# A change to a kernel

A Trainium2 kernel in Tile. Each change is traced through the code before it is run; then its result is given, and at the end why.

## The inputs

From the reference program:

~~~python
D_MODEL = 1024
BATCH = 1
SEQ = 256
DEPTH = 2
D_MIX = D_MODEL
HEAD_DIM = 64
RWKV_WIDTH = D_MIX // 2
RWKV_HEADS = RWKV_WIDTH // HEAD_DIM
MOBA_WIDTH = D_MIX - RWKV_WIDTH
MOBA_HEADS = MOBA_WIDTH // HEAD_DIM
DECAY_LORA = 64
ICLR_LORA = 64
GATE_LORA = 128
RWKV_PROJ = 3 * RWKV_WIDTH + DECAY_LORA + ICLR_LORA + GATE_LORA
MOBA_PROJ = 3 * MOBA_WIDTH
D_PROJ = RWKV_PROJ + MOBA_PROJ
LNX_EPS = 64e-5
MOBA_BLOCK = 256
MOBA_TOPK = 3
MOBA_Q_CHUNK = 16
REL_BUCKETS = 32
REL_MAX_DISTANCE = 1024
MEM_LEN = 256
XATTN_HEADS = 4
XATTN_HEAD_DIM = D_MODEL // XATTN_HEADS
D_FF = ((8 * D_MODEL // 3 + 127) // 128) * 128
FFN_RES_WEIGHT = 0.5
NORM_EPS = 1e-6
kernel_name = "hybrid_rwkv7_moba_macaron"
_drawn_inputs = setup_inputs
def setup_inputs(seed: int = 0) -> dict:
    key = jax.random.key(seed)
    ks = iter(jax.random.split(key, 40))
    f32 = jnp.float32
    def nrm(shape, scale):
        return scale * jax.random.normal(next(ks), shape, f32)
    def dense(fan_in, fan_out):
        return nrm((DEPTH, fan_in, fan_out), fan_in ** -0.5)
    def gain(n):
        return 1.0 + nrm((DEPTH, n), 0.02)
    W = RWKV_WIDTH
    return {
        "x": nrm((BATCH, SEQ, D_MODEL), 1.0),
        "mem": nrm((BATCH, MEM_LEN, D_MODEL), 1.0),
        "rel_bias": nrm((MOBA_HEADS, REL_BUCKETS), 0.5),
        "final_norm_g": 1.0 + nrm((D_MODEL,), 0.02),
        "ffn1_norm_g": gain(D_MODEL),
        "ffn1_w_in": dense(D_MODEL, 2 * D_FF),
        "ffn1_w_out": dense(D_FF, D_MODEL),
        "mix_norm_g": gain(D_MODEL),
        "w_mix_in": dense(D_MODEL, D_PROJ),
        "w_mix_out": dense(D_MIX, D_MODEL),
        "rwkv_mu": jax.random.uniform(next(ks), (DEPTH, RWKV_PROJ), f32),
        "rwkv_w0": jnp.linspace(-6.0, -1.0, W, dtype=f32)[None, :] + nrm((DEPTH, W), 0.1),
        "rwkv_w_up": nrm((DEPTH, DECAY_LORA, W), 0.5 * DECAY_LORA ** -0.5),
        "rwkv_a0": nrm((DEPTH, W), 0.1),
        "rwkv_a_up": dense(ICLR_LORA, W),
        "rwkv_g_up": dense(GATE_LORA, W),
        "rwkv_k_k": 0.85 + nrm((DEPTH, W), 0.02),
        "rwkv_k_a": 1.0 + nrm((DEPTH, W), 0.02),
        "rwkv_r_k": nrm((DEPTH, RWKV_HEADS, HEAD_DIM), 0.1),
        "rwkv_ln_g": gain(W),
        "rwkv_ln_b": nrm((DEPTH, W), 0.02),
        "xattn_norm_g": gain(D_MODEL),
        "mem_norm_g": gain(D_MODEL),
        "xattn_w_q": dense(D_MODEL, D_MODEL),
        "xattn_w_kv": dense(D_MODEL, 2 * D_MODEL),
        "xattn_w_o": dense(D_MODEL, D_MODEL),
        "ffn2_norm_g": gain(D_MODEL),
        "ffn2_w_in": dense(D_MODEL, 2 * D_FF),
        "ffn2_w_out": dense(D_FF, D_MODEL),
    }
def setup_inputs(seed=0):
    import zlib
    import numpy as np
    out = dict(_drawn_inputs(seed))
    spreads = {}
    factors = {'final_norm_g': 3.007,
     'ffn1_norm_g': 4.018,
     'rwkv_w_up': 2.992,
     'rwkv_a0': 2.693,
     'rwkv_k_k': 8.0,
     'rwkv_k_a': 4.998,
     'rwkv_ln_g': 5.605,
     'rwkv_ln_b': 5.243,
     'xattn_norm_g': 8.0,
     'mem_norm_g': 8.0,
     'ffn2_norm_g': 5.361}
    for name, (base, spread) in spreads.items():
        noise = np.random.default_rng([zlib.crc32(name.encode()), seed]).standard_normal(out[name].shape)
        drawn = base * np.exp(spread * noise) if base else spread * noise
        out[name] = jnp.asarray(drawn.astype(out[name].dtype))
    for name, factor in factors.items():
        out[name] = (out[name] * factor).astype(out[name].dtype)
    return out
~~~

## The kernel

This version passes the check below. Parts that the changes do not touch are left out, as marked.

~~~python
import math
from itertools import islice
from contextlib import ExitStack, nullcontext
import concourse.bass as bass
import concourse.tile as tile
from concourse import mybir
FT = mybir.dt.float32
FR = mybir.dt.float32r
I32 = mybir.dt.int32
AF = mybir.ActivationFunctionType
OP = mybir.AluOpType
AX = mybir.AxisListType
D = 1024
S = 256
L = 2
DFF = 2816
NB = DFF // 256
KT = D // 128
CH = 64
NCH = S // CH
NORM_EPS = 1e-6
LNX_EPS = 64e-5
DECAY_C = math.exp(-0.5)
NEG = -1e30
XA, XBB, XY = 1.3, 0.0, 1.2
XI, XM, XC, XG = 1.0, 2.6, 1.2, 1.0
SQ = 3
AF_, AO = (7, 5), (3, 3)
HN, HM = 2, ("square", "scaled")
CU = {"b": 1, "ffn": 1, "out": 1, "tail": 2, "a": 2, "q": 2, "qk": 1, "v": 1, "w": 1}
RS = -0.5 * (3.0 / 8.0) ** 3
WB = 5
HEAP = {"e": 14, "xn": 4, "kv": 2, "sv": 2, "mo": 6, "ym": 2}
SMALL = {"k1": 6, "k2": 4, "k3": 2, "k4": 6, "n16": 4, "n1": 6, "nr": 4}
BANKS = {"acc": 4, "tr": 2, "pm": 2}
G_FFN1, G_MIX, G_XA, G_MEM, G_FFN2 = 0, 8, 16, 24, 32
P_MU, P_W0, P_A0, P_KK, P_KA, P_RK, P_LNG, P_LNB = 40, 54, 58, 62, 66, 70, 74, 78
NPAR = 82
C_ID, C_MB, C_MK, C_BO, C_IND, C_SCAN, C_EYE, C_PAR = 0, 128, 256, 384, 512, 514, 770, 1026
NCON = 1028
def body(tc, ctx, I, out):
    nc = tc.nc
    cons = ctx.enter_context(tc.tile_pool(name="cons", bufs=1))
    wp = ctx.enter_context(tc.tile_pool(name="wp", bufs=1))
    hp = ctx.enter_context(tc.tile_pool(name="hp", bufs=1))
    sp = ctx.enter_context(tc.tile_pool(name="sp", bufs=1))
    ps = ctx.enter_context(tc.tile_pool(name="ps", bufs=1, space=bass.MemoryType.PSUM))
    dr = ctx.enter_context(tc.tile_pool(name="dr", bufs=1, space=bass.MemoryType.DRAM))
    V = nc.vector
    A = nc.scalar
    count = [0]
    loads = []
    marks, hold = {}, []
    def nm(p):
        count[0] += 1
        return f"{p}{count[0]}"
    def H(shape, dt=FT, name="h", tag="e"):
        return hp.tile(shape, dt, name=nm(name), tag=tag, bufs=HEAP[tag])
    def SM(shape, dt=FT, name="s", tag="sm"):
        return sp.tile(shape, dt, name=nm(name), tag=tag, bufs=SMALL.get(tag, 8))
    def BANK(tag):
        return ps.tile([128, 512], FT, name=nm(tag), tag=tag, bufs=BANKS[tag])
    def tt(out_, a, b, op):
        return V.tensor_tensor(out=out_, in0=a, in1=b, op=op)
    def stt(out_, a, s, b, op0, op1):
        V.scalar_tensor_tensor(out_, a, s, b, op0=op0, op1=op1)
    def copy(out_, in_, **k):
        return A.activation(out_, in_, AF.Copy, **k)
    def split(hi, lo, src):
        c = copy(hi, src)
        tt(lo, src, hi.bitcast(FT), OP.subtract)
        return c.ins
    def in_two(z):
        return z[:, 0:256], z[:, 256:512]
    def after(ins):
        return tc.issue_after(ins[0]) if ins else nullcontext()
    def mm(o, a, b, start=True, stop=True):
        nc.tensor.matmul(o, a, b, start=start, stop=stop, skip_group_check=True)
    def mm3(o, a, b, first, last):
        mm(o, a[0], b[0], first, False)
        mm(o, a[0], b[1], False, False)
        mm(o, a[1], b[0], False, last)
    def load(src, cuts, heap=False):
        raw = wp.tile([128, 2048], FT, name=nm("raw"), tag="raw", bufs=2)
        loads.append(nc.sync.dma_start(raw, src).ins)
        halves, pieces = [], []
        for i in range(2):
            if heap:
                hi, lo = (H([128, 1024], FR, "wb") for _ in range(2))
            else:
                hi, lo = (wp.tile([128, 1024], FR, name=nm(t), tag=t, bufs=WB) for t in ("whi", "wlo"))
# ... lines 92 to 97 left out
    def unit(src, cuts, heap=False, behind=()):
        halves, pieces = preload.pop() if preload else load(src, cuts, heap)
        with ExitStack() as st:
            if hold and hold.pop():
                for m in HM:
                    st.enter_context(tc.issue_after(marks[m]))
            for i, z in enumerate(pieces):
                with after(behind if 2 * i >= len(pieces) else []):
                    split(*z)
        return halves
# ... lines 108 to 111 left out
        def square():
            if n == 1:
                stt(t, r, v, r, OP.mult, OP.mult)
            else:
                tt(t, r, r, OP.mult)
                tt(t, t, v, OP.mult)
# ... lines 118 to 123 left out
    x = [cons.tile([128, D], FT, name=f"x{t}") for t in range(2)]
    con = cons.tile([128, NCON], FT, name="con")
    par = cons.tile([128, L, NPAR], FT, name="par")
    nc.scalar.dma_start(par[:, 0, 0:8], I["params"][:, 0, 0:8])
    ident = con[:, C_ID:C_ID + 128]
    omu = cons.tile([128, L, 14], FT, name="omu")
    aux = cons.tile([128, L, 12], FT, name="aux")
    def aux_params():
        with tc.issue_after(loads[-1]):
            nc.sync.dma_start(con[:, 128:NCON], I["consts"][:, 128:NCON])
            nc.sync.dma_start(par[:, 0, 8:NPAR], I["params"][:, 0, 8:NPAR])
            nc.sync.dma_start(par[:, 1, :], I["params"][:, 1, :])
        V.tensor_scalar(omu, par[:, :, P_MU:P_MU + 14], -1.0, 1.0, op0=OP.mult, op1=OP.add)
        V.tensor_scalar(aux[:, :, 0:4], par[:, :, P_KK:P_KK + 4], -RS, None, op0=OP.mult)
        V.tensor_scalar(aux[:, :, 4:8], par[:, :, P_KA:P_KA + 4], -1.0, None, op0=OP.mult)
        V.tensor_scalar(aux[:, :, 8:12], par[:, :, P_LNG:P_LNG + 4], RS, None, op0=OP.mult)
    def norm_rows(xt):
        ss = SM([128, 2], name="ss", tag="n2")
        for n in range(2):
            junk = SM([128, 512], name="junk", tag="k2")
            marks["square"] = A.activation(junk, xt[:, n * 512:(n + 1) * 512], AF.Square, scale=1.0 / 32.0,
                                           accum_out=ss[:, n:n + 1]).ins
        v = SM([128, 1], name="v", tag="n1")
        V.tensor_scalar(v, ss[:, 0:1], ss[:, 1:2], NORM_EPS, op0=OP.add, op1=OP.add)
        return rsqrt(v, 1, "n1")
    def spread(rs):
        p = BANK("tr")
        for t, r in enumerate(rs):
            rb = SM([128, 128], name="rb", tag="k1")
            V.tensor_scalar(rb, r.to_broadcast([128, 128]), RS, None, op0=OP.mult)
            nc.tensor.transpose(p[:, t * 128:(t + 1) * 128], rb, ident)
        rT = H([128, S], name="rT", tag="mo")
        copy(rT, p[:, 0:S])
        return rT
    def norm_T(xt, t, put):
        r = norm_rows(xt)
        for n in range(2):
            xs = SM([128, 512], name="xs", tag="k2")
            marks["scaled"] = V.tensor_scalar(xs, xt[:, n * 512:(n + 1) * 512], r, RS, op0=OP.mult,
                                              op1=OP.mult).ins
            p = BANK("tr").rearrange("p (k t) -> p k t", k=4)
            for k in range(4):
                nc.tensor.transpose(p[:, k, :], xs[:, k * 128:(k + 1) * 128], ident)
            put(n, p)
    def XT(tag="xn"):
        return [H([128, 2, 2, S], FR, "xt", tag) for _ in range(4)]
    def tok(xT, k, t):
        return tuple(xT[k // 2][:, k % 2, i, t * 128:(t + 1) * 128] for i in range(2))
    def feat(xT, k):
        return tuple(xT[k // 2][:, k % 2, i, :] for i in range(2))
    def put_pair(xT, j, src):
        split(xT[j][:, :, 0, :], xT[j][:, :, 1, :], src)
    def normed(g):
# ... lines 177 to 181 left out
            def put(n, p):
                for k in range(4):
                    kk = 4 * n + k
                    hi, lo = tok(xT, kk, t)
                    with after(last[-1:]):
                        c = copy(hi, p[:, k, :], scale=g[:, kk:kk + 1]).ins
                    stt(lo, p[:, k, :], g[:, kk:kk + 1], hi.bitcast(FT), OP.mult, OP.subtract)
                    if pieces:
                        with after([c]):
                            last.append(split(*pieces[kk]))
# ... lines 192 to 194 left out
    def proj_b(xT, ws):
        ws = [tuple(a.rearrange("p (k n) -> p k n", k=2) for a in h) for h in ws]
        acc = []
        for t in range(2):
            acc.append(BANK("acc"))
            for k in range(KT):
                mm3(acc[t], tok(xT, k, t), tuple(a[:, k % 2, :] for a in ws[k // 2]),
                    k == 0, k == KT - 1)
            yield acc[t]
    ready = []
    def ahead(src, u):
        if u == 0:
            ready.clear()
        ready.extend(unit(src[u], CU["b"], True))
    def col_a(acc, xT, w):
        w = tuple(a.rearrange("p (k m) -> p k m", k=KT) for a in w)
        for k in range(KT):
            mm3(acc, tuple(a[:, k, :] for a in w), feat(xT, k), k == 0, k == KT - 1)
    def proj_a(xT, src, cuts):
        acc = BANK("acc").rearrange("p (c t) -> p c t", c=2)
        for c, w in enumerate(unit(src, cuts)):
            col_a(acc[:, c, :], xT, w)
        return acc
    def proj_out(lhs, src, nk, scale, post, following=None, split_tail=False):
        acc = [[BANK("acc") for _ in range(2)] for _ in range(2)]
        nu = nk // 2
        def do(w, k, t, n):
            mm3(acc[t][n], lhs(k, t), tuple(a[:, n * 512:(n + 1) * 512] for a in w),
                k == 0, k == nk - 1)
# ... lines 224 to 252 left out
    def run(gen):
        for _ in gen:
            pass
    def ffn(xT, w_in, w_out, post, following, early=None, first=None, scale=None):
        early = early or {}
        hT = [None] * (DFF // 256)
        def put_h(j, i, p):
            if hT[j] is None:
                hT[j] = H([128, 2, 2, S], FR, "hT")
            split(hT[j][:, i, 0, :], hT[j][:, i, 1, :], p)
# ... lines 263 to 271 left out
        for j in range(2, DFF // 128):
            sums = []
            for half_ in unit(w_in[j], CU["ffn"]):
                w = tuple(a.rearrange("p (k m) -> p k m", k=KT) for a in half_)
                acc = BANK("acc")
                for k in range(KT):
                    mm(acc, w[0][:, k, :], xT[k // 2][:, k % 2].rearrange("p i t -> p (i t)"),
                       k == 0, False)
                    mm(acc[:, 0:S], w[1][:, k, :], feat(xT, k)[0], False, k == KT - 1)
                z = SM([128, S], name="z", tag="k1")
                copy(z, acc[:, S:2 * S])
                tt(z, acc[:, 0:S], z, OP.add)
                if scale and not sums:
                    tt(z, z, scale[1], OP.mult)
                sums.append(z)
            A.activation(sums[0], sums[0], AF.Silu)
            tt(sums[0], sums[0], sums[1], OP.mult)
            put_h(j // 2, j % 2, sums[0])
            for f in early.get(j, ()):
                f()
        run(proj_out(lambda k, t: tok(hT, k, t), w_out, DFF // 128, scale[2] if scale else [0.5] * 2,
                     post, following))
    mems = []
    def mem_tokens():
        for t in range(2):
            mems.append(H([128, D], name="mem"))
            with tc.issue_after(loads[-1]):
                nc.sync.dma_start(mems[t], I["mem"][t])
        for n in range(2):
            mems.append(H([128, 4, S], name="memT"))
            with tc.issue_after(loads[-1]):
                nc.sync.dma_start(mems[2 + n], I["memt"][:, 4 * n:4 * n + 4, :])
    def mem_norm():
        rT = spread([norm_rows(mems[t]) for t in range(2)])
        for n in range(2):
            m = mems[2 + n]
            nc.gpsimd.tensor_tensor(out=m, in0=m, in1=rT[:, None, :].to_broadcast([128, 4, S]), op=OP.mult)
            for l in range(L):
                o = H([128, 4, S], name="memG")
                for k in range(4):
                    c = G_MEM + 4 * n + k
                    nc.gpsimd.tensor_scalar(o[:, k, :], m[:, k, :], par[:, l, c:c + 1], None, op0=OP.mult)
                nc.gpsimd.dma_start(scr_mem[l, n], o.rearrange("p c t -> p (c t)"))
    def mem_load(l):
        m = [H([128, 4, S], name="memT", tag="sv") for _ in range(2)]
        for n in range(2):
            nc.gpsimd.dma_start(m[n].rearrange("p c t -> p (c t)"), scr_mem[l, n])
        return m
    def mem_operand(m):
        mT = XT()
        for j in range(4):
            src = m[j // 2][:, 2 * (j % 2):2 * (j % 2) + 2, :]
            copy(mT[j][:, :, 0, :], src)
            marks["memory" if j else "first"] = tt(mT[j][:, :, 1, :], src, mT[j][:, :, 0, :].bitcast(FT), OP.subtract).ins
        return mT
    def xattn(l, xT, kTf, vx, post, following):
        v, vgen = vx
        kT = XT("e")
        for j in range(4):
            put_pair(kT, j, kTf[j // 2][:, 2 * (j % 2):2 * (j % 2) + 2, :])
        qT = XT("e")
        oT = [None] * 4
        P_ = {}
        def scores(h):
            put_pair(qT, h, proj_a(xT, I["w_q"][l, h], CU["q"]))
            s = BANK("pm").rearrange("p (t m) -> p t m", t=2)
            for t in range(2):
                for k in range(2):
                    mm3(s[:, t, :], tok(qT, 2 * h + k, t), feat(kT, 2 * h + k), k == 0, k == 1)
            m = SM([128, 2], name="m", tag="n2")
            V.tensor_reduce(m, s, axis=AX.X, op=OP.max)
            V.tensor_scalar(m, m, -1.0 / 16.0, None, op0=OP.mult)
            e = SM([128, 2, S], name="e", tag="k2")
            z = SM([128, 2], name="z", tag="n2")
            for t in range(2):
                A.activation(e[:, t, :], s[:, t, :], AF.Exp, bias=m[:, t:t + 1], scale=1.0 / 16.0,
                             accum_out=z[:, t:t + 1])
            V.reciprocal(z, z)
# ... lines 350 to 352 left out
        def mixv(h):
            e = P_[h]
            p = BANK("tr").rearrange("p (k t) -> p k t", k=2)
            for t in range(2):
                for k in range(2):
                    nc.tensor.transpose(p[:, k, t * 128:(t + 1) * 128],
                                        e[:, t, k * 128:(k + 1) * 128], ident)
            pT = tuple(SM([128, 2, S], FR, name="pT", tag="k2") for _ in range(2))
            split(pT[0], pT[1], p)
            o = BANK("pm").rearrange("p (c t) -> p c t", c=2)
            for c in range(2):
                for k in range(2):
                    c0 = (h % 2) * 256 + c * 128
                    mm3(o[:, c, :], tuple(v[h // 2][k][:, i, c0:c0 + 128] for i in range(2)),
                        tuple(a[:, k, :] for a in pT), k == 0, k == 1)
            oT[h] = H([128, 2, 2, S], FR, "oT", "xn")
            put_pair(oT, h, o)
        vgen()
        for h in range(4):
            scores(h)
            if h:
                mixv(h - 1)
        og = proj_out(lambda k, t: tok(oT, k, t), I["w_o"][l], KT, None, post, following)
        next(og)
        mixv(3)
        run(og)
    scr_t = dr.tile([8, 384], FT, name="scr_t")
    scr_b = dr.tile([128, 8 * 384], FT, name="scr_b")
    table = []
    def bias_load():
        oh = SM([32, S], name="oh", tag="k2")
        rel = SM([32, 8], name="rel", tag="n16")
        table.extend((rel, oh))
        with tc.issue_after(loads[-1]):
            nc.sync.dma_start(oh, I["onehot"])
            nc.sync.dma_start(rel, I["rel_t"])
    def moba_bias():
        rel, oh = table
        u = SM([8, 384], name="u", tag="k2")
        V.memset(u[:, 256:384], NEG)
        p = BANK("pm")
        mm(p[0:8, 0:S], rel, oh)
        copy(u[:, 0:S], p[0:8, 0:S], scale=8.0)
        nc.gpsimd.dma_start(scr_t, u)
        t = scr_t[:, :]
        nc.gpsimd.dma_start(scr_b, bass.AP(tensor=t.tensor, offset=t.offset, ap=[[0, 128], [1, 8 * 384]]))
    def moba(qT, kT, v, yT):
        scr = scr_b[:, :]
        cols = (slice(0, 128), slice(128, 384))
        probs, pTs = {}, {}
        def load_bias(p):
            if p < 4:
                bias[p] = SM([128, 2, S], name="bp", tag="k3")
                nc.gpsimd.dma_start(bias[p], bass.AP(
                    tensor=scr.tensor, offset=scr.offset + 2 * p * 384 + 127,
                    ap=[[8 * 384 - 1, 128], [384, 2], [1, S]]))
# ... lines 409 to 433 left out
        def turned(p):
            lg = probs.pop(p)
            q = [BANK("acc")[:, 0:384].rearrange("p (k t) -> p k t", k=3) for _ in range(2)]
            for e in range(2):
                for k in range(3):
                    nc.tensor.transpose(q[e][:, k, :], lg[e][:, k * 128:(k + 1) * 128], ident)
            pT = [SM([128, 3, 128], name="mpT", tag="k4") for _ in range(2)]
            for e in range(2):
                copy(pT[1 - e], q[1 - e])
            pTs[p] = pT
        def values(p):
            pT = pTs.pop(p)
            o = BANK("acc")
            for t in range(2):
                for k in range(t + 1):
                    for e in range(2):
                        h = 2 * p + e
                        mm(o[half(e), t * 128:(t + 1) * 128], v[k][:, h * 64:h * 64 + 64],
                           pT[e][:, t + k, :], k == 0, k == t)
            split(yT[0][:, p, :], yT[1][:, p, :], o[:, 0:S])
# ... lines 454 to 463 left out
    scr_mem = dr.tile([L, 2, 128, D], FT, name="scr_mem")
    UA = cons.tile([128, 16, 32], FT, name="UA")
    nc.gpsimd.memset(UA, 0.0)
    def half(e):
        return slice(e * 64, e * 64 + 64)
    def rwkv(l, xT, yT):
        P = lambda c, p: par[:, l, c + p:c + p + 1]
        X = lambda c, p: aux[:, l, c + p:c + p + 1]
        f2 = lambda z: z.rearrange("p c t -> p (c t)")
        ch = lambda z: z.rearrange("p c (n t) -> p c n t", n=NCH)
        ups = H([128, 1024], name="ups")
        nc.gpsimd.dma_start(ups, I["ups"][l])
        def shifted(u, dst):
            acc = proj_a(xT, I["w_mixa"][l, u], CU["a"])
            for c in range(2):
                ct = 2 * u + c
                copy(dst[:, c, :], acc[:, c, :], scale=omu[:, l, ct:ct + 1])
                stt(dst[:, c, 1:S], acc[:, c, 0:S - 1], P(P_MU, ct), dst[:, c, 1:S], OP.mult, OP.add)
        wa = SM([128, 2, S], name="wa", tag="k2")
        shifted(0, wa)
        A.activation(wa[0:64, 0, :], wa[0:64, 0, :], AF.Tanh)
        A.activation(wa[:, 1, :], wa[:, 1, :], AF.Sigmoid)
        k, r, v = (H([128, 4, S], name="rkv") for _ in range(3))
        shifted(1, k[:, 0:2])
        sg, a, g, G1 = (H([128, 4, S], name=n) for n in ("sg", "a", "g", "G1"))
        low = [[BANK(tag).rearrange("p (c t) -> p c t", c=2) for _ in range(2)] for tag in ("pm", "tr")]
        for p in range(4):
            for which in range(2):
                rr = half(which)
                mm(low[p // 2][which][:, p % 2, :], ups[rr, p * 128:(p + 1) * 128], wa[rr, 0, :])
        for p in range(4):
            for which in range(2):
                A.activation((sg, a)[which][:, p, :], low[p // 2][which][:, p % 2, :], AF.Sigmoid,
                             bias=P((P_W0, P_A0)[which], p))
        for j in range(2):
            ac = BANK("acc").rearrange("p (c t) -> p c t", c=2)
            for c in range(2):
                p = 2 * j + c
                mm(ac[:, c, :], ups[:, 512 + p * 128:512 + (p + 1) * 128], wa[:, 1, :])
            for c in range(2):
                V.tensor_scalar(G1[:, 2 * j + c, :], ac[:, c, :], X(8, 2 * j + c), None, op0=OP.mult)
            copy(g[:, 2 * j:2 * j + 2, :], ac)
        shifted(2, k[:, 2:4])
        kk = H([128, 4, S], name="kk")
        sq = H([128, 4, S], name="sq")
        for p in range(4):
            V.tensor_scalar(kk[:, p, :], k[:, p, :], X(0, p), None, op0=OP.mult)
        A.activation(sq, kk, AF.Square, scale=1.0 / RS)
        Lc = H([128, 4, S], name="Lc")
        for p in range(4):
            V.tensor_tensor_scan(Lc[:, p, :], con[:, C_SCAN:C_SCAN + S], sg[:, p, :], 0.0,
                                 op0=OP.mult, op1=OP.add)
        G = H([128, 4, NCH, 65], name="G")
        nc.gpsimd.memset(G[:, :, :, 0:1], 1.0)
        A.activation(G[:, :, :, 1:65], ch(Lc), AF.Exp, scale=-DECAY_C)
        Gi = H([128, 4, S], name="Gi")
        A.activation(Gi, Lc, AF.Exp, scale=DECAY_C)
        shifted(3, r[:, 0:2])
        pn = BANK("pm")
        for t in range(2):
            for p in range(4):
                mm(pn[:, t * 8 + 2 * p:t * 8 + 2 * p + 2], sq[:, p, t * 128:(t + 1) * 128],
                   con[:, C_IND:C_IND + 2])
        nv = SM([128, 16], name="nv", tag="n16")
        V.tensor_scalar(nv, pn[:, 0:16], 1e-24, None, op0=OP.max)
        rn = rsqrt(nv, 16, "n16")
        rb = H([128, 16, 64], name="rb")
        V.tensor_copy(rb, rn[:, :, None].to_broadcast([128, 16, 64]))
        km = H([128, 4, S], name="km")
        for p in range(4):
            A.activation(km[:, p, :], a[:, p, :], AF.Identity, bias=X(4, p), scale=P(P_KA, p))
        stt(f2(km), f2(km), 1.0, f2(k), OP.add, OP.mult)
        shifted(4, r[:, 2:4])
        for j in range(2):
            nb = BANK("tr").rearrange("p (c t) -> p c t", c=2)
            for c in range(2):
                for t in range(2):
                    s0 = t * 8 + 2 * (2 * j + c)
                    nc.tensor.transpose(nb[:, c, t * 128:(t + 1) * 128], rb[:, s0:s0 + 2, :], ident)
            tt(kk[:, 2 * j:2 * j + 2, :], nb, kk[:, 2 * j:2 * j + 2, :], OP.mult)
        stt(f2(a), f2(a), -1.0, f2(kk), OP.mult, OP.mult)
        shifted(5, v[:, 0:2])
        shifted(6, v[:, 2:4])
        pv = lambda z, cp: ch(z)[:, :, 2 * cp:2 * cp + 2, :].rearrange("p c n t -> p n c t")
        uc = lambda e: slice(e * 64, e * 64 + 64)
        dc = lambda e: slice((1 - e) * 64, (1 - e) * 64 + 64)
        BK = [H([128, 2, 4, 128], name="BK") for _ in range(2)]
        for cp in range(2):
            tt(BK[cp][:, :, :, 0:64], pv(a, cp), pv(Gi, cp), OP.mult)
            tt(BK[cp][:, :, :, 64:128], pv(km, cp), pv(Gi, cp), OP.mult)
        BV = km
        for p in range(4):
            stt(BV[:, p, :], r[:, p, :], P(P_RK, p), km[:, p, :], OP.mult, OP.mult)
        ZL = [[None, None] for _ in range(2)]
        for cp in range(2):
            Gp = lambda i: G[:, :, 2 * cp:2 * cp + 2, i:i + 64]
            two = lambda z: ch(z)[:, :, 2 * cp:2 * cp + 2, :]
            tt(two(kk), two(kk), Gp(0), OP.mult)
            tt(two(r), two(r), Gp(1), OP.mult)
            for e in range(2):
                hs = half(e)
                ZL[e][cp] = H([128, 2, 4, 128], name="ZL")
                copy(ZL[e][cp][hs, :, :, uc(e)], pv(kk, cp)[hs])
                copy(ZL[e][cp][hs, :, :, dc(e)], pv(r, cp)[hs])
        yield XA
        yield XBB
        XB = [H([128, 2, 4, 128], name="XB") for _ in range(2)]
        BT = [H([128, 2, 4, 128], name="BT") for _ in range(2)]
        quads = [slice(32 * b, 32 * b + 32) for b in range(4)]
        UD = SM([128, 16, 4, 4, 2], name="UD", tag="k2")
        for c in range(NCH):
            cp, cc = divmod(c, 2)
            pxs = [BANK(("pm", "tr")[cc]).rearrange("p (c t) -> p c t", c=4) for _ in range(2)]
            for p in range(4):
                for e in range(2):
                    hs = half(e)
                    for i in range(2):
                        mm(pxs[i][half(e ^ i), p, :], BK[cp][hs, cc, p, half(i)], ZL[e][cp][hs, cc, p, :])
            tt(XB[cp][:, cc], pxs[0], con[:, None, C_MB:C_MB + 128].to_broadcast([128, 4, 128]), OP.mult)
            for e in range(2):
                ho = half(1 - e)
                tt(ZL[e][cp][ho, cc], pxs[1][ho], con[ho, None, C_MK:C_MK + 128].to_broadcast([64, 4, 128]),
                   OP.mult)
            yield 2 * XY
            if cc:
                for b in range(4):
                    c0 = (b // 2) * 64 + (b % 2) * 32
                    z = XB[cp][quads[b], :, :, c0:c0 + 32]
                    copy(UD[quads[b], :, 2 * cp:2 * cp + 2].rearrange("p i n c b -> p (n c) b i"),
                         z.rearrange("p n c (b i) -> p (n c) b i", b=2))
                    r16 = slice(32 * b, 32 * b + 16)
                    nc.gpsimd.tensor_copy(UA[r16, cp * 8:cp * 8 + 8, 16:32],
                                          z[0:16, :, :, 16:32].rearrange("p n c t -> p (n c) t"))
        yield None
        UT = SM([128, 16, 2, 16], name="UT", tag="k2")
        V.transpose(UT.rearrange("p i b j -> p (i b j)"), UD.rearrange("p i n c b -> p (i n c b)"))
        both = SM([128, 512], name="both", tag="k2")
        ub, mb = (z.rearrange("p (a b) -> p a b", a=16) for z in in_two(both))
        ud, md = (z.rearrange("p (x r) -> p x r", x=2)[:, :, c:c + 128].rearrange(
# ... lines 603 to 605 left out
        V.tensor_scalar(ubT, UT[:, :, 0, :], par2[0], None, op0=OP.mult)
        stt(ubT, UT[:, :, 1, :], par2[1], ubT, OP.mult, OP.add)
        nc.gpsimd.tensor_copy(mb, con[:, C_EYE:C_EYE + 256].rearrange("p (a b) -> p a b", a=16))
        for c in range(NCH):
            cp, cc = divmod(c, 2)
            pb = BANK(("tr", "pm")[cc]).rearrange("p (c t) -> p c t", c=4)
            for p in range(4):
                nc.tensor.transpose(pb[:, p, :], BK[cp][:, cc, p, :], ident)
            copy(BT[cp][:, cc, :, 0:64], pb[:, :, 0:64])
            for e in range(2):
                copy(BT[cp][half(1 - e), cc, :, 64:128], pb[half(e), :, 64:128])
        for i in range(6, -1, -1):
            n = 7 - i
# ... lines 619 to 626 left out
            yield 2 * XI
        lo, hi = slice(0, 8), slice(8, 16)
        pr = SM([128, 8, 8, 8], name="pr", tag="k2")
        um2 = SM([128, 8, 8], name="um2", tag="k1")
        tt(pr, mb[:, hi, None, hi].to_broadcast([128, 8, 8, 8]),
           ub[:, None, lo, hi].to_broadcast([128, 8, 8, 8]), OP.mult)
        V.tensor_reduce(um2, pr, axis=AX.X, op=OP.add)
        yield 2 * XI
        pr = SM([128, 8, 8, 8], name="pr", tag="k2")
        tt(pr, um2[:, :, None, :].to_broadcast([128, 8, 8, 8]),
           mb[:, lo, lo].rearrange("p l c -> p c l")[:, None, :, :].to_broadcast([128, 8, 8, 8]), OP.mult)
        V.tensor_reduce(mb[:, hi, lo], pr, axis=AX.X, op=OP.add)
        M, W2 = (SM([128, 16, 32], name=n, tag="k2") for n in ("M", "W2"))
        for z, zz in ((mb.rearrange("p a b -> p b a"), M), (mb, W2)):
            ex = SM([128, 16, 2, 16], name="ex", tag="k2")
            for b in range(2):
                V.tensor_scalar(ex[:, :, b, :], z, par2[b], None, op0=OP.mult)
            marks["inverse"] = V.transpose(zz.rearrange("p n (b i) -> p i n b", b=2), ex.rearrange("p i b j -> p (i b j)")).ins
        W = H([128, 16, 64], name="W")
        for e in range(2):
            nc.gpsimd.memset(W[e * 64 + 32:e * 64 + 64, :, 0:32], 0.0)
        SV = []
        pvt = []
        def values(c):
            if c >= NCH:
                return
            sv = H([128, 4, 2, 2, 64], name="SV", tag="sv")
            t, f = divmod(c, 2)
            if f == 0:
                pvt[:] = [BANK("tr").rearrange("p (c t) -> p c t", c=4)]
                for p in range(4):
                    nc.tensor.transpose(pvt[0][:, p, :], v[:, p, t * 128:(t + 1) * 128], ident)
            for e in range(2):
                copy(sv[half(1 - e), :, e, :, :],
                     pvt[0][half(f), :, None, e * 64:e * 64 + 64].to_broadcast([64, 4, 2, 64]))
            SV.append(sv)
        values(0)
        for e in range(2):
            nc.gpsimd.memset(SV[0][half(e), :, e, 0, :], 0.0)
        hq = [slice(e * 64, e * 64 + 32) for e in range(2)]
        hr = [slice(e * 64 + 32, e * 64 + 64) for e in range(2)]
        def inverse(cp):
            ix = slice(cp * 8, cp * 8 + 8)
            at = lambda i: cp * 8 + i
            T1, TB = (SM([128, 8, 32], name=n, tag="k1") for n in ("T1", "TB"))
            p1 = BANK("tr")[:, 0:256].rearrange("p (c t) -> p c t", c=8)
            for i in range(8):
                for q in quads:
                    mm(p1[q, i, :], UA[q, at(i), :], M[q, at(i), :])
            copy(T1, p1)
            yield XM
            p2, p3 = (z.rearrange("p (c t) -> p c t", c=8) for z in in_two(BANK("tr")))
            for i in range(8):
                for q in hq:
                    mm(p3[q, i, :], W2[q, at(i), :], T1[q, i, :])
            for i in range(8):
                for q in quads:
                    mm(p2[q, i, :], T1[q, i, :], W2[q, at(i), :])
            for q in hq:
                tt(M[q, ix, :], p3[q], M[q, ix, :], OP.add)
            tt(W2[:, ix, :], p2, W2[:, ix, :], OP.add)
            yield XM
            p4 = BANK("tr")[:, 0:256].rearrange("p (c t) -> p c t", c=8)
            for i in range(8):
                for e in range(2):
                    mm(p4[hr[e], i, :], XB[cp][hq[e], i // 4, i % 4, e * 64 + 32:e * 64 + 64],
                       M[hq[e], at(i), :])
            for e in range(2):
                copy(TB[hr[e]], p4[hr[e]])
                copy(W[hq[e], ix, 0:32], W2[hq[e], ix, :])
                copy(W[hr[e], ix, 32:64], W2[hr[e], ix, :])
            yield XM
            p5 = BANK("tr")[:, 0:256].rearrange("p (c t) -> p c t", c=8)
            for i in range(8):
                for e in range(2):
                    mm(p5[hq[e], i, :], TB[hr[e], i, :], W2[hr[e], at(i), :])
            for e in range(2):
                copy(W[hq[e], ix, 32:64], p5[hq[e]])
            yield XM
        levels = inverse(0)
        yield next(levels)
        values(1)
        yield from levels
        second = inverse(1)
        for j in range(2):
            pb = BANK("pm").rearrange("p (c t) -> p c t", c=2)
            for c in range(2):
                mm(pb[:, c, :], con[:, C_BO:C_BO + 128], BV[:, 2 * j + c, :])
            tt(BV[:, 2 * j:2 * j + 2, :], pb, v[:, 2 * j:2 * j + 2, :], OP.mult)
        for p in range(4):
            stt(BV[:, p, :], BV[:, p, :], P(P_LNB, p), g[:, p, :], OP.add, OP.mult)
        ys = []
        def chunk(c):
            cp, cc = divmod(c, 2)
            pz = BANK("pm").rearrange("p (c e t) -> p c e t", c=4, e=2)
            sv = SV[c]
            def from_state(part):
                for p in range(4):
                    for e in range(2):
                        o = half(e ^ part)
                        mm(pz[o, p, part, :], ZL[e][cp][:, cc, p, o], sv[:, p, e, 0, :], part == 0 and p == 0,
                           False)
            from_state(0)
            R = SM([128, 4, 64], name="R", tag="k1")
            V.tensor_copy(R, pz[:, :, 0, :])
            if c:
                values(c + 1)
            yield XC
            pa = BANK("pm").rearrange("p (s c t) -> p s c t", s=2, c=4)
            for p in range(4):
                for e in range(2):
                    mm(pa[half(e), 0, p, :], W[half(e), c * 4 + p, :], R[half(e), p, :])
            copy(sv[half(0), :, 0, 1, :], pa[half(0), 0])
            V.tensor_copy(sv[half(1), :, 1, 1, :], pa[half(1), 0])
            yield XC
            from_state(1)
            if c < NCH - 1:
                for p in range(4):
                    for e in range(2):
                        mm(pa[half(e), 1, p, :], BT[cp][:, cc, p, half(e)], sv[:, p, e, 1, :])
                ge = G[:, :, c, 64:65].to_broadcast([128, 4, 64])
                st = SM([128, 4, 64], name="st", tag="k1") if c else None
                for e in range(2):
                    hs = half(e)
                    src = pa[hs, 1]
                    if c:
                        tt(st[hs], src, sv[hs, :, e, 0, :], OP.add)
                        src = st[hs]
                    tt(SV[c + 1][hs, :, e, 0, :], src, ge[hs], OP.mult)
                yield XC
            for p in range(4):
                for e in range(2):
                    mm(pz[half(1 - e), p, 1, :], XB[cp][half(e), cc, p, dc(e)], sv[half(e), p, e, 1, :],
                       False, True)
            if cc == 0:
                ys[:] = [SM([128, 2, 4, 64], name="y", tag="k2")]
            y = ys[0]
            copy(y[:, cc], pz[:, :, 1, :])
            if cc == 0:
                return
            y = y.rearrange("p n c t -> p (n c) t")
            mu = SM([128, 8], name="mu", tag="n8")
            V.tensor_reduce(mu, y, axis=AX.X, op=OP.add, negate=True)
            V.tensor_scalar(mu, mu, 1.0 / 64.0, None, op0=OP.mult)
            tt(y, y, mu[:, :, None].to_broadcast([128, 8, 64]), OP.add)
            y2 = SM([128, 8, 64], name="y2", tag="k2")
            A.activation(y2, y, AF.Square, scale=0.125)
            va = SM([128, 8], name="va", tag="n8")
            V.tensor_reduce(va, y2, axis=AX.X, op=OP.add)
            V.tensor_scalar(va, va, LNX_EPS, None, op0=OP.add)
            rv = rsqrt(va, 8, "n8")
            yield XG
            tt(y, y, rv[:, :, None].to_broadcast([128, 8, 64]), OP.mult)
            yf = SM([128, 4, 128], name="yf", tag="k2")
            for i in range(2):
                py = BANK("tr").rearrange("p (c t) -> p c t", c=4)
                for p in range(4):
                    nc.tensor.transpose(py[0:64, p, :], y[:, i * 4 + p, :], ident)
                for e in range(2):
                    hs = half(e)
                    tt(yf[hs, :, i * 64:i * 64 + 64], py[0:64, :, half(1 - e)],
                       G1[hs, :, (2 * cp + i) * 64:(2 * cp + i) * 64 + 64], OP.mult)
            tt(yf, yf, BV[:, :, cp * 128:cp * 128 + 128], OP.add)
            split(yT[cp][0], yT[cp][1], yf)
        for c in range(NCH):
            for w in chunk(c):
                if c < 2:
                    next(second, None)
                    w *= 2
                yield w
    def mix(l, xT, post):
        mv = [H([128, 512], name="mv", tag="mo") for _ in range(2)]
        for t, acc in enumerate(proj_b(xT, ready)):
            copy(mv[t], acc)
        ym = (H([128, 4, S], FR, "yh", "ym"), H([128, 4, S], FR, "yl", "ym"))
        yr = [[H([128, 4, 128], FR, "yr", "mo") for _ in range(2)] for _ in range(2)]
        kT = []
        v = []
        def v_block(mT, n):
            v.append([H([128, 2, 512], FR, "v") for _ in range(2)])
            acc = [BANK(("acc", "pm")[n]) for _ in range(2)]
            for u in range(2):
                for i, w in enumerate(unit(I["w_v"][l, 2 * n + u], CU["vw"[n]],
                                          behind=() if n or u else [marks["first"]])):
                    w = tuple(a.rearrange("p (k n) -> p k n", k=2) for a in w)
                    for t in range(2):
                        for j in range(2):
                            k = 4 * u + 2 * i + j
                            mm3(acc[t], tok(mT, k, t), tuple(a[:, j, :] for a in w), k == 0, k == KT - 1)
                    yield 2.6
            for t in range(2):
                split(v[n][t][:, 0, :], v[n][t][:, 1, :], acc[t])
        def lhs(k, t):
            if k < 4:
                return tuple(a[:, k, t * 128:(t + 1) * 128] for a in ym)
            return tuple(a[:, k - 4, :] for a in yr[t])
        og = proj_out(lhs, I["w_mixo"][l], KT, None, post, split_tail=True)
        def pieces(xT, src, dst):
            acc = BANK("acc").rearrange("p (c t) -> p c t", c=2)
            for c, w in enumerate(unit(src, CU["qk"])):
                col_a(acc[:, c, :], xT, w)
                if c:
                    copy(dst, acc)
                yield 2.6
        q, k = ([H([128, 2, S], name="mqk", tag="mo") for _ in range(2)] for _ in range(2))
        memT = mem_load(l)
        att = moba(q, k, mv, ym)
        next(att)
        def early():
            for j in range(2):
                for i, z in enumerate((q, k)):
                    yield from pieces(xT, I["w_mixa"][l, 7 + 2 * i + j], z[j])
        def late(mT):
            kT.extend(H([128, 4, S], name="kT", tag="kv") for _ in range(2))
            for u in range(4):
                yield from pieces(mT, I["w_k"][l, u], kT[u // 2][:, 2 * (u % 2):2 * (u % 2) + 2, :])
        def others(mT):
            yield from v_block(mT, 0)
            ks = late(mT)
            yield from islice(ks, 5)
            for i, w in enumerate(att):
                yield w
                if i % 4 == 1:
                    yield from islice(ks, 1)
            yield from ks
            for _ in islice(og, 2):
                yield 5.2
        fill = early()
        due = 0.0
        for w in rwkv(l, xT, yr):
            if w is None:
                run(fill)
                mT = mem_operand(memT)
                fill = others(mT)
                due = 0.0
            else:
                due += w
                while due > 0:
                    due -= next(fill, 1e9)
        run(fill)
        run(og)
        return kT, (v, lambda: run(v_block(mT, 1)))
    norms = [(l, g) for l in range(L) for g in (G_FFN1, G_MIX, G_XA, G_FFN2)]
    ops = [normed(par[:, l, g:g + 8]) for l, g in norms]
    def last(t):
        r = norm_rows(x[t])
        o = H([128, D], name="o")
        for n in range(2):
            s = slice(n * 512, (n + 1) * 512)
            tt(o[:, s], x[t][:, s], gf[:, s], OP.mult)
        for n in range(2):
            s = slice(n * 512, (n + 1) * 512)
            if n:
                copy(o[:, s], o[:, s], scale=r)
            else:
                V.tensor_scalar(o[:, s], o[:, s], r, None, op0=OP.mult)
# ... lines 883 to 885 left out
    def start():
        warm, lut = (SM([128, 128], name=n, tag="k3") for n in ("warm", "lut"))
        V.memset(warm, 0.0)
        nc.gpsimd.memset(lut[:, 0:1], 0.0)
        A.activation(lut[:, 0:1], lut[:, 0:1], AF.Silu)
        pw = BANK("pm")
        for _ in range(8):
            mm(pw[:, 0:128], warm, warm)
        g = par[:, 0, G_FFN1:G_FFN1 + 8]
        xr = [H([128, 4, S], name="xr", tag="ym") for _ in range(2)]
        raw = [wp.tile([128, 2048], FT, name=nm("raw"), tag="raw", bufs=2) for _ in range(2)]
        for a, b in ((0, 1), (1, 2), (2, 4), (4, 6), (6, 8)):
            i = a // 4
            nc.sync.dma_start(xr[i][:, a - 4 * i:b - 4 * i, :], I["xt"][:, a:b, :])
            c = slice((a - 4 * i) * 512, (b - 4 * i) * 512)
            nc.sync.dma_start(raw[i][:, c], I["w_f1i"][0, i][:, c])
        nc.sync.dma_start(x[0], I["x"][0])
        nc.scalar.dma_start(con[:, C_ID:C_ID + 128], I["consts"][:, C_ID:C_ID + 128])
        acc = [BANK("acc") for _ in range(2)]
        for k in range(KT):
            if k % 2 == 0:
                w = [wp.tile([128, 2, 512], FR, name=nm(t), tag=t, bufs=WB) for t in ("whi", "wlo")]
# ... lines 908 to 926 left out
    first, scale = start()
# ... lines 928 to 934 left out
        kT, vx = mix(l, xT[1], post[1])
# ... lines 936 to 958 left out
def _onehot(np):
    n = np.arange(255, -1, -1)
    nf = np.maximum(n, 1).astype(np.float32)
    large = 16 + (np.log(nf / np.float32(16)) / np.float32(math.log(64.0)) * np.float32(16)).astype(np.int32)
    b = np.where(n < 16, n, np.minimum(large, 31))
    return (np.arange(32)[:, None] == b[None, :]).astype(np.float32)
def _layout(np, z):
    z = {k: np.asarray(v) for k, v in z.items()}
    def k_rows(w, kt, n):
        l, k, _ = w.shape
        return np.ascontiguousarray(
            w.reshape(l, k // (128 * kt), kt, 128, n).transpose(0, 1, 3, 2, 4)).reshape(l, -1, 128, kt * n)
    def col_pairs(w):
        l, _, n = w.shape
        return np.ascontiguousarray(
            w.reshape(l, KT, 128, n // 256, 2, 128).transpose(0, 3, 2, 4, 1, 5)).reshape(l, n // 256, 128, 2048)
    def blocks(w):
        l, _, n = w.shape
        w = w.reshape(l, 2, 4, 128, n // 512, 512).transpose(0, 4, 1, 3, 2, 5)
        return np.ascontiguousarray(w).reshape(l, n // 256, 128, 2048)
    def gate_up(w):
        g, u = w[:, :, :DFF], w[:, :, DFF:]
        first = blocks(np.concatenate([g[:, :, :256], u[:, :, :256]], 2))
        rest = np.stack([g[:, :, 256:].reshape(L, D, -1, 128), u[:, :, 256:].reshape(L, D, -1, 128)], 3)
        return np.concatenate([first, col_pairs(rest.reshape(L, D, -1))], 1)
    wi = z["w_mix_in"]
    W = 512
# ... lines 986 to 991 left out
    def cols(a):
        return a.reshape(L, -1, 128).transpose(0, 2, 1)
    mu = z["rwkv_mu"]
    mu = np.concatenate([mu[:, 3 * W:], mu[:, W:2 * W], mu[:, 0:W], mu[:, 2 * W:3 * W]], 1)
# ... lines 996 to 1023 left out
def kernel(**inputs):
# ... lines 1025 to 1029 left out
    I = {k[3:-5]: nc.dram_tensor(k, a.shape, mybir.dt.from_np(a.dtype), kind="ExternalInput").ap()
         for k, a in arrays.items()}
    out = nc.dram_tensor("out_0_dram", (1, S, D), FT, kind="ExternalOutput").ap()
# ... lines 1033 to 1038 left out
~~~

## The check

Each version is built for the chip and then run in the instruction-level simulator with its race detector on. The run must end, and the outputs must be finite and agree with the reference within bounds. A version can fail by a data race, a semaphore race, a deadlock, NaN or inf, wrong values, a read of memory that it has not written, or a refusal by the build. The simulator fills memory that was never written with NaN and refuses most reads of bytes that still belong to an earlier tile. Tile gives a tile its slot at its first write; tiles of one tag take their slots in the order in which the code first writes them, while other ready work may be reordered; a deadlock over slots is found when the kernel is built.

## Change 1, to the kernel above

~~~diff
--- before.py
+++ after.py
@@ -679,13 +679,16 @@
             for i in range(8):
                 for q in hq:
                     mm(p3[q, i, :], W2[q, at(i), :], T1[q, i, :])
+            for q in hq:
+                tt(M[q, ix, :], p3[q], M[q, ix, :], OP.add)
+            yield XM / 2
             for i in range(8):
                 for q in quads:
                     mm(p2[q, i, :], T1[q, i, :], W2[q, at(i), :])
-            for q in hq:
-                tt(M[q, ix, :], p3[q], M[q, ix, :], OP.add)
-            tt(W2[:, ix, :], p2, W2[:, ix, :], OP.add)
-            yield XM
+            for z, c in ((hr, slice(32, 64)), (hq, slice(0, 32))):
+                for q in z:
+                    tt(W[q, ix, c], p2[q], W2[q, ix, :], OP.add)
+            yield XM / 2
             p4 = BANK("tr")[:, 0:256].rearrange("p (c t) -> p c t", c=8)
             for i in range(8):
                 for e in range(2):
@@ -693,21 +696,17 @@
                        M[hq[e], at(i), :])
             for e in range(2):
                 copy(TB[hr[e]], p4[hr[e]])
-                copy(W[hq[e], ix, 0:32], W2[hq[e], ix, :])
-                copy(W[hr[e], ix, 32:64], W2[hr[e], ix, :])
             yield XM
             p5 = BANK("tr")[:, 0:256].rearrange("p (c t) -> p c t", c=8)
             for i in range(8):
                 for e in range(2):
-                    mm(p5[hq[e], i, :], TB[hr[e], i, :], W2[hr[e], at(i), :])
+                    mm(p5[hq[e], i, :], TB[hr[e], i, :], W[hr[e], at(i), 32:64])
             for e in range(2):
                 copy(W[hq[e], ix, 32:64], p5[hq[e]])
             yield XM
         levels = inverse(0)
         yield next(levels)
         values(1)
-        yield from levels
-        second = inverse(1)
         for j in range(2):
             pb = BANK("pm").rearrange("p (c t) -> p c t", c=2)
             for c in range(2):
@@ -715,6 +714,8 @@
             tt(BV[:, 2 * j:2 * j + 2, :], pb, v[:, 2 * j:2 * j + 2, :], OP.mult)
         for p in range(4):
             stt(BV[:, p, :], BV[:, p, :], P(P_LNB, p), g[:, p, :], OP.add, OP.mult)
+        yield from levels
+        second = inverse(1)
         ys = []
         def chunk(c):
             cp, cc = divmod(c, 2)
@@ -767,8 +768,7 @@
             y = y.rearrange("p n c t -> p (n c) t")
             mu = SM([128, 8], name="mu", tag="n8")
             V.tensor_reduce(mu, y, axis=AX.X, op=OP.add, negate=True)
-            V.tensor_scalar(mu, mu, 1.0 / 64.0, None, op0=OP.mult)
-            tt(y, y, mu[:, :, None].to_broadcast([128, 8, 64]), OP.add)
+            stt(y, mu[:, :, None].to_broadcast([128, 8, 64]), 1.0 / 64.0, y, OP.mult, OP.add)
             y2 = SM([128, 8, 64], name="y2", tag="k2")
             A.activation(y2, y, AF.Square, scale=0.125)
             va = SM([128, 8], name="va", tag="n8")
@@ -778,14 +778,14 @@
             yield XG
             tt(y, y, rv[:, :, None].to_broadcast([128, 8, 64]), OP.mult)
             yf = SM([128, 4, 128], name="yf", tag="k2")
+            py = BANK("tr").rearrange("p (c t) -> p c t", c=4)
             for i in range(2):
-                py = BANK("tr").rearrange("p (c t) -> p c t", c=4)
                 for p in range(4):
-                    nc.tensor.transpose(py[0:64, p, :], y[:, i * 4 + p, :], ident)
-                for e in range(2):
-                    hs = half(e)
-                    tt(yf[hs, :, i * 64:i * 64 + 64], py[0:64, :, half(1 - e)],
-                       G1[hs, :, (2 * cp + i) * 64:(2 * cp + i) * 64 + 64], OP.mult)
+                    for e in range(2):
+                        ho = half(1 - e)
+                        nc.tensor.transpose(py[half(e), p, i * 64:i * 64 + 64], y[ho, i * 4 + p, :],
+                                            ident[ho, ho])
+            tt(yf, py, G1[:, :, cp * 128:cp * 128 + 128], OP.mult)
             tt(yf, yf, BV[:, :, cp * 128:cp * 128 + 128], OP.add)
             split(yT[cp][0], yT[cp][1], yf)
         for c in range(NCH):
@@ -843,10 +843,10 @@
         def others(mT):
             yield from v_block(mT, 0)
             ks = late(mT)
-            yield from islice(ks, 5)
+            yield from islice(ks, 4)
             for i, w in enumerate(att):
                 yield w
-                if i % 4 == 1:
+                if i in (2, 5, 8, 10):
                     yield from islice(ks, 1)
             yield from ks
             for _ in islice(og, 2):
~~~

### Trace

1. Hunks, in order.
(a) `inverse`: the `M` add moves ahead of the `p2` matmuls, with a new `yield XM / 2` between. The `W2` update becomes adds from `p2` and `W2` straight into `W`. PSUM tag `tr`, Vector in place of Scalar.
(b) The two copies into `W` go. `p5` takes `W[hr[e], at(i), 32:64]` as its moving operand.
(c) The `BO`/`BV` work on `pm` banks moves ahead of `yield from levels`; `second = inverse(1)` follows it.
(d) The mean: `tensor_scalar` plus `tt` become one `stt`.
(e) `py`: two `tr` banks become one, filled by 64x64 transposes; a single `tt` into `yf`.
(f) `others`: `islice(ks, 4)`, then one step at i = 2, 5, 8, 10.

2. Hunk (a), the shared bank. `p2, p3 = ... in_two(BANK("tr"))` puts p2 at columns 0-255 and p3 at 256-511 of one bank. The new order is p3 matmuls by TensorE, p3 read by Vector, p2 matmuls by TensorE. Does a p2 write collide with the p3 read? Both belong to one tile, and same-bank accesses of two engines within a tensor are serialised. Does p2's `start=True` damage p3? The Trainium skill's PSUM page states that `first_mm` clears bits over the bank, not data. Every matmul here is a complete group, so nothing accumulates later. p3's data survives even until a late read.

3. Values of (a). Old: `W2[:, ix] += p2`, then `W[hq, ix, 0:32]` and `W[hr, ix, 32:64]` copied from it. New: `tt(W[q, ix, c], p2[q], W2[q, ix, :], OP.add)` for hr with 32:64 and hq with 0:32. p2[q] is [32, 8, 32], W2[q, ix, :] is [32, 8, 32], and W's slice is [32, 8, 32]. One input is PSUM and one SBUF, output fp32: legal for Vector. hq is partitions 0-31 and 64-95, hr is 32-63 and 96-127, so all four quadrants are covered.

Does any reader still expect the updated W2? Inside `inverse`, p3 uses W2 as stationary and p2 uses it as moving operand, both before the former update. Besides the two copies into `W`, p5 was the only later reader and now takes W. The second call uses ix 8..15, untouched by the first. No stale reader remains among the printed lines.

4. Hunk (b). `W[hr[e], at(i), 32:64]` was written by the hr pass of the new loop for all eight i of that cp. Stationary `TB[hr[e]]` and moving `W[hr[e]]` both start at 32 or 96. Output p5[hq[e]] is as before. Is W complete before `pa` reads `W[half(e), c * 4 + p, :]`? The four blocks are hr 0:32 (gpsimd memset to 0.0), hr 32:64 and hq 0:32 (new adds), and hq 32:64 (copy from p5). Complete.

5. Generator counts. `inverse` now yields five times (2.6, 1.3, 1.3, 2.6, 2.6; the sum is still 4 XM). For `second`, the advances happen only while c < 2. Chunk 0 yields three times and returns at `cc == 0`. Chunk 1 yields three XC and one XG. That is seven advances.
- #1: p1, T1.
- #2: p3 and the M add.
- #3: p2 and W.
- #4: p4 and TB.
- #5: p5 and W's last block.
- #6: exhausted; #7 returns the default.
W entries 8..15 are therefore all written, in code order, before chunk 2 reads them.

6. Does the `tr` bank held over the new yield leave three live `tr` tiles on two slots? For `second` it is held from #2 to #3, both in chunk 0. Between them chunk 0 runs `from_state(1)` and the state update, on `pm` banks only. `values(2)`, which takes a `tr` bank and holds it until `values(3)` in chunk 2, is called in chunk 1, after #3. At #4 and #5 there are pvt plus p4 or p5: two. At chunk 1's tail there are pvt plus one py: two. For `inverse(0)`, pvt is live only over p1; `values(1)` ends it before p3. Fill work runs during the yields; its printed parts use `acc`. Part of `moba` is left out, so its use of `tr` cannot be read.

7. SBUF slots. T1 (`k1`, 6 slots) lives from #1 to #3 alongside R of chunk 0; TB lives from #4 to #5 alongside R. At most four by the printed lines. In `k2`, W2 now ends at #3 and M at #4, where formerly M ended at #3 and W2 at #4. One of the pair is live between #3 and #4 either way, so y, y2 and yf see the same room.

8. Hunk (c). `pb` banks are used and released one at a time, and the chunk's first `pz` comes later. BV aliases km, whose last other reader is the BK and BV building earlier. v and g are complete by then and nobody rewrites them. Chunks read BV only at their tails. Harmless.

9. Hunk (d). `stt(y, mu_b, 1/64, y, mult, add)` gives y + mu/64, with mu equal to minus the sum by `negate=True`. Shapes are [128, 8, 64] throughout. in1 and out have the identical pattern, so this is an elementwise in-place operation. Both SBUF inputs start at partition 0, so no quadrant hazard. mu has no later reader expecting the scaled value.

10. Hunk (e), values. Old: the e half of yf used `py[0:64, :, half(1 - e)]`, the transpose of y rows half(1-e). New: `py[half(e), p, i*64:i*64+64]` is the transpose of `y[ho, i*4+p, :]`, ho = half(1-e). For i=0, p=0, e=0: y rows 64-127 go to py partitions 0-63, columns 0-63. For i=1, p=3, e=1: y rows 0-63, entry 7, go to partitions 64-127, columns 64-127. All 128 partitions, four p and both i are covered, so py holds no unwritten element. G1's slice cp*128..+128 joins the two old 64-wide slices in the same order.

11. Legality of (e). Input [64, 64] and `ident[ho, ho]` share partitions ho; the latter is a diagonal block of the identity, hence itself an identity. Output is [64, 64] at start 0 or 64. The tensor-engine page of the Trainium skill takes row position from the operands' start and column position from the output's start, each at 0/32/64/96. Positions (64, 0) and (0, 64) qualify.

Do two row tiles meet in one bank? They do: rows 64-127 write quadrants 0-1, rows 0-63 write quadrants 2-3. The vendor's wording on the PSUM page warns against different row tiles using one bank together, while the measured error was for one bank × quadrant. Here no quadrant is written by both row tiles. `pxs[i][half(e ^ i)]` has the same split, though that alone does not prove the transpose form; the remaining doubt is small.

12. Hunk (f). `late` has eight steps, two per piece. After four, two pieces are finished and no `acc` bank is held; formerly five left one held. The third piece now holds a bank over att steps 3-5, the fourth over 9-10. Formerly the holds were over 0-1 and 6-9. The old 6-9 span already had one held bank beside four consecutive att steps. The moba schedule is partly left out, but `turned` takes two banks and `values` one, within four. `yield from ks` finishes any remainder. Att never starts or proceeds later than before, so release of the `mo` tiles ahead of `yr` is not delayed. Unit order is unchanged.

13. Weighing. No fault was found. The riskiest new access is the 64x64 transpose pair into a shared `tr` bank, closed by `py[half(e), p, ...]` against `y[ho, ...]`, which gives each row tile its own quadrants. Next is W's completion for chunk 2, closed by seven advances against five yields. Small doubts remain over unseen moba slots and the half-size transpose. The forecast is a pass.

Verdict before the run: it passes the check (chance of passing: 87 in 100).

### Result

The version deadlocked.

~~~text
DeadlockException: Deadlock detected!
Tile W532_3212 (needed by I-3213, InstMemset from kernel.py::647) is waiting for a slot of tag 'e' of pool 'hp' (bufs=14); all of that tag's slots are held by BT458_2680, BT459_2681, G1394_2190, G410_2302, XB456_2678, XB457_2679, ZL446_2629, ZL447_2632, ZL448_2637, ZL449_2640, km423_2397, rkv384_2119, v498_3042, v499_3043.
Tile bp1624_10013 (needed by I-10014, InstDMACopy from kernel.py::406) is waiting for a slot of tag 'k3' of pool 'sp' (bufs=2); all of that tag's slots are held by bp1438_8599, bp1614_9966.
Tile whi719_4429 (needed by I-4433, InstActivation from kernel.py::68) is waiting for a slot of tag 'whi' of pool 'wp' (bufs=5); all of that tag's slots are held by whi671_4233, whi673_4235, whi676_4247, whi678_4249, whi717_4427.
Tile raw727_4498 (needed by I-4499, InstDMACopy from kernel.py::85) is waiting for a slot of tag 'raw' of pool 'wp' (bufs=2); all of that tag's slots are held by raw716_4425, raw721_4459.
If the tiles on a line above must be live at the same time, raise bufs= for their tag or give some of them another tag.
  line 1033, in kernel: with tile.TileContext(nc) as tc:
~~~

## Why change 1 failed

Another version passed the same check. Against the failing version (the hunks that bear on the fault; 3 others are left out):

~~~diff
--- before.py
+++ after.py
@@ -30,8 +30,8 @@
 CU = {"b": 1, "ffn": 1, "out": 1, "tail": 2, "a": 2, "q": 2, "qk": 1, "v": 1, "w": 1}
 RS = -0.5 * (3.0 / 8.0) ** 3
 WB = 5
-HEAP = {"e": 14, "xn": 4, "kv": 2, "sv": 2, "mo": 6, "ym": 2}
-SMALL = {"k1": 6, "k2": 4, "k3": 2, "k4": 6, "n16": 4, "n1": 6, "nr": 4}
+HEAP = {"e": 15, "xn": 4, "kv": 2, "sv": 2, "mo": 6, "ym": 2}
+SMALL = {"k1": 6, "k2": 4, "k3": 2, "k4": 4, "n16": 4, "n8": 4, "n1": 6, "nr": 4}
 BANKS = {"acc": 4, "tr": 2, "pm": 2}
 G_FFN1, G_MIX, G_XA, G_MEM, G_FFN2 = 0, 8, 16, 24, 32
 P_MU, P_W0, P_A0, P_KK, P_KA, P_RK, P_LNG, P_LNB = 40, 54, 58, 62, 66, 70, 74, 78
@@ -513,9 +514,8 @@
         for p in range(4):
             V.tensor_tensor_scan(Lc[:, p, :], con[:, C_SCAN:C_SCAN + S], sg[:, p, :], 0.0,
                                  op0=OP.mult, op1=OP.add)
-        G = H([128, 4, NCH, 65], name="G")
-        nc.gpsimd.memset(G[:, :, :, 0:1], 1.0)
-        A.activation(G[:, :, :, 1:65], ch(Lc), AF.Exp, scale=-DECAY_C)
+        G = H([128, 4, S], name="G")
+        A.activation(G, Lc, AF.Exp, scale=-DECAY_C)
         Gi = H([128, 4, S], name="Gi")
         A.activation(Gi, Lc, AF.Exp, scale=DECAY_C)
         shifted(3, r[:, 0:2])
@@ -556,10 +556,9 @@
             stt(BV[:, p, :], r[:, p, :], P(P_RK, p), km[:, p, :], OP.mult, OP.mult)
         ZL = [[None, None] for _ in range(2)]
         for cp in range(2):
-            Gp = lambda i: G[:, :, 2 * cp:2 * cp + 2, i:i + 64]
             two = lambda z: ch(z)[:, :, 2 * cp:2 * cp + 2, :]
-            tt(two(kk), two(kk), Gp(0), OP.mult)
-            tt(two(r), two(r), Gp(1), OP.mult)
+            tt(two(kk)[:, :, :, 1:64], two(kk)[:, :, :, 1:64], two(G)[:, :, :, 0:63], OP.mult)
+            tt(two(r), two(r), two(G), OP.mult)
             for e in range(2):
                 hs = half(e)
                 ZL[e][cp] = H([128, 2, 4, 128], name="ZL")
@@ -745,7 +744,7 @@
                 for p in range(4):
                     for e in range(2):
                         mm(pa[half(e), 1, p, :], BT[cp][:, cc, p, half(e)], sv[:, p, e, 1, :])
-                ge = G[:, :, c, 64:65].to_broadcast([128, 4, 64])
+                ge = ch(G)[:, :, c, 63:64].to_broadcast([128, 4, 64])
                 st = SM([128, 4, 64], name="st", tag="k1") if c else None
                 for e in range(2):
                     hs = half(e)
~~~

The message lists all 14 `e` slots: G1, G, km (reused as `BV`), rkv384, two BT, two XB, four ZL, v498, v499: 1+1+1+1+2+2+4+2 = 14. W532 would be the fifteenth. rkv384 is the `v` of `rwkv`, since `k` and `r` are last read before `W` is written; its last reads are the `values(2)` transposes into a new `tr` bank in `chunk(1)`.

Before the change those could run without `W`: `p5` read `W2`, so every earlier `tr` tile could be first written. Only `p5` kept its bank, for the copy into `W`; `p1`, `p2`/`p3` and `p4` of `second` passed through the other bank, then `values(2)` ran, `v` was released and `W` got its slot.

Now `mm(p5[hq[e], i, :], TB[hr[e], i, :], W[hr[e], at(i), 32:64])` needs `W` before `p5` is first written, and the adds from `p2` hold their bank until `W` exists. Tiles of one tag are first written in code order (the stated Tile rule), so `values(2)` waits behind `p5`, `v` stays, and `W` never starts. The raw, whi and bp waits are likely consequences.

The repair's `"e": 15` gives `W` its own slot and cures the cycle. The `G` hunks cut the largest printed `e` tile from 4160 to 4096 bytes, which with `"k4": 4` helps pay for it.

On a chip. The build stops while the instructions are being ordered, so no program exists and nothing reaches a chip.

The trace in hindsight. Step 6 went wrong. It counted `tr` banks along the code's path and noted that `values(2)` "is called in chunk 1, after #3", but assumed `W` already had a slot. Step 4 likewise proved `W` complete for its readers without asking when its first write, the gpsimd memset, could be placed. No step counted tag `e`, although `p5` gained a dependence on a tile of that tag.

The printed code showed it: `HEAP = {"e": 14, ...}`, the fourteen `e` tiles still needed when `W` is first written, and `values(c + 1)` as the last reader of `v`. Comparing the old `p5` operand `W2` with the new `W[..., 32:64]` shows the early release of `v` being cut off.

Step 8 asked only whether `v` was complete and rewritten, not when it is released. The `stt` mean, the transposes and the `others` schedule are not what the message reports, and no printed hunk of the repair touches them.

To carry over. When a matmul's operand is moved to a tile of another tag, check whether that tile's slot depends on a release that lies later in the order of the matmul's own output tag; count the live tiles of the operand's tag at its first write.
